# A change to a kernel

A Trainium2 kernel in raw Bass. Each change is traced through the code before it is run; then its result is given, and at the end why.

## The inputs

From the reference program:

~~~python
D_MODEL = 2048
BATCH = 1
SEQ = 256
DEPTH = 1
HEAD_DIM = 128
Q_BLOCK = 128
NEG = -1e30
FORCE = 1e9
EPS = 1e-6
MOBA_HEADS = 8
MOBA_BLOCK = 256
MOBA_TOPK = 3
MOBA_WIDTH = MOBA_HEADS * HEAD_DIM
NSA_HEADS = 8
NSA_KV_HEADS = 2
NSA_GROUP = NSA_HEADS // NSA_KV_HEADS
NSA_CMP_LEN = 32
NSA_CMP_STRIDE = 16
NSA_SLC_BLOCK = 64
NSA_TOPN = 8
NSA_WINDOW = 512
NSA_WIDTH = NSA_HEADS * HEAD_DIM
NSA_KV_WIDTH = NSA_KV_HEADS * HEAD_DIM
GLA_HEADS = 4
GLA_DK = 128
GLA_DV = 256
GLA_RANK = 16
GLA_TAU = 16.0
GLA_CHUNK = 64
GLA_KEY_WIDTH = GLA_HEADS * GLA_DK
GLA_WIDTH = GLA_HEADS * GLA_DV
N_BRANCH = 3
IN_SPLITS = (MOBA_WIDTH, MOBA_WIDTH, MOBA_WIDTH,
             NSA_WIDTH, 6 * NSA_KV_WIDTH, 3 * NSA_HEADS,
             GLA_KEY_WIDTH, GLA_KEY_WIDTH, GLA_WIDTH,
             GLA_RANK, GLA_WIDTH,
             N_BRANCH * D_MODEL)
IN_WIDTH = sum(IN_SPLITS)
MOE_GROUPS = 4
MOE_EXPERTS_PER_GROUP = 8
MOE_EXPERTS = MOE_GROUPS * MOE_EXPERTS_PER_GROUP
MOE_TOPK = 2
def setup_inputs(seed: int = 0) -> dict:
    key = jax.random.key(seed)
    ks = jax.random.split(key, 24)
    L = DEPTH
    def nrm(k, shape, scale):
        return jax.random.normal(k, shape, jnp.float32) * scale
    return {
        'x': nrm(ks[0], (BATCH, SEQ, D_MODEL), 1.0),
        'norm1_g': 1.0 + nrm(ks[1], (L, D_MODEL), 0.02),
        'w_in': nrm(ks[2], (L, D_MODEL, IN_WIDTH), D_MODEL ** -0.5),
        'nsa_cmp_pe': nrm(ks[3], (L, 2, NSA_CMP_LEN, HEAD_DIM), 0.1),
        'nsa_cmp_w1': nrm(ks[4], (L, 2, NSA_CMP_LEN * HEAD_DIM, HEAD_DIM), (NSA_CMP_LEN * HEAD_DIM) ** -0.5),
        'nsa_cmp_w2': nrm(ks[5], (L, 2, HEAD_DIM, HEAD_DIM), HEAD_DIM ** -0.5),
        'gla_wa': nrm(ks[6], (L, GLA_RANK, GLA_KEY_WIDTH), GLA_RANK ** -0.5),
        'gla_ba': nrm(ks[7], (L, GLA_KEY_WIDTH), 0.02),
        'gla_norm_g': 1.0 + nrm(ks[8], (L, GLA_DV), 0.02),
        'w_br_moba': nrm(ks[9], (L, MOBA_WIDTH, D_MODEL), MOBA_WIDTH ** -0.5),
        'w_br_nsa': nrm(ks[10], (L, NSA_WIDTH, D_MODEL), NSA_WIDTH ** -0.5),
        'w_br_gla': nrm(ks[11], (L, GLA_WIDTH, D_MODEL), GLA_WIDTH ** -0.5),
        'w_out': nrm(ks[12], (L, D_MODEL, D_MODEL), D_MODEL ** -0.5),
        'norm2_g': 1.0 + nrm(ks[13], (L, D_MODEL), 0.02),
        'router_group_w': nrm(ks[14], (L, D_MODEL, MOE_GROUPS), D_MODEL ** -0.5),
        'router_group_b': nrm(ks[15], (L, MOE_GROUPS), 0.01),
        'router_expert_w': nrm(ks[16], (L, D_MODEL, MOE_EXPERTS), D_MODEL ** -0.5),
        'router_expert_b': nrm(ks[17], (L, MOE_EXPERTS), 0.01),
        'expert_w_gate': nrm(ks[18], (L, MOE_EXPERTS, D_MODEL, MOE_FF), D_MODEL ** -0.5),
        'expert_w_up': nrm(ks[19], (L, MOE_EXPERTS, D_MODEL, MOE_FF), D_MODEL ** -0.5),
        'expert_w_down': nrm(ks[20], (L, MOE_EXPERTS, MOE_FF, D_MODEL), MOE_FF ** -0.5),
        'final_norm_g': 1.0 + nrm(ks[21], (D_MODEL,), 0.02),
    }
def setup_inputs(seed=0):
    import zlib
    import numpy as np
    out = dict(_drawn_inputs(seed))
    spreads = {}
    factors = {'gla_ba': 8.0,
     'gla_norm_g': 15.165,
     'router_group_b': 64.0,
     'router_expert_b': 24.459,
     'final_norm_g': 7.653,
     'nsa_cmp_pe': 5.072,
     'norm2_g': 3.544}
    for name, (base, spread) in spreads.items():
        noise = np.random.default_rng([zlib.crc32(name.encode()), seed]).standard_normal(out[name].shape)
        drawn = base * np.exp(spread * noise) if base else spread * noise
        out[name] = __import__('jax').numpy.asarray(drawn.astype(out[name].dtype))
    for name, factor in factors.items():
        out[name] = (out[name] * factor).astype(out[name].dtype)
    return out
~~~

## The kernel

This version passes the check below. Parts that the changes do not touch are left out, as marked.

~~~python
from contextlib import ExitStack
import concourse.bass as bass
from concourse import mybir
from concourse.alu_op_type import AluOpType as ALU
F32 = mybir.dt.float32
F32R = mybir.dt.float32r
I32 = mybir.dt.int32
ACT = mybir.ActivationFunctionType
AX_X = mybir.AxisListType.X
P = 128
T = 256
TT = T // P
D = 2048
KT = D // P
HD = 128
SCALE = HD ** -0.5
NEG = -1e30
EPS = 1e-6
TAU = 16.0
CMP_LEN, CMP_STRIDE = 32, 16
NCMP = (T - CMP_LEN) // CMP_STRIDE + 1
MH = NH = 8
KVH = 2
GH, GDV = 4, 256
LEVELS = 8
NE, GROUPS = 32, 4
EPG = NE // GROUPS
FF = 512
FT = FF // P
SLOTS = 64
NPAIR = NE // 2
W = 512
C_MQ, C_MK, C_MV, C_NQ, C_NKV = 0, 1024, 2048, 3072, 4096
C_NG = C_NKV + 1536
C_GQ = C_NG + 24
C_GK = C_GQ + 512
C_GV = C_GK + 512
C_GA = C_GV + 1024
C_GG = C_GA + 16
C_MG = C_GG + 1024
UK, CW = 8, 256
USIZE = UK * CW
N_CG = D // CW
FM_COLS = ([C_GQ, C_GQ + CW, C_GK, C_GK + CW] + [C_MQ + CW * i for i in range(8)]
           + [C_NQ + CW * i for i in range(4)]
           + [C_NKV, C_NKV + CW, C_NKV + 2 * CW, C_NKV + 4 * CW])
TM_COLS = ([C_MV + CW * i for i in range(4)] + [C_GV + CW * i for i in range(4)]
           + [C_NKV + 3 * CW, C_NKV + 5 * CW] + [C_GG + CW * i for i in range(4)])
N_FM, N_TM = len(FM_COLS), len(TM_COLS)
N_GROUP = N_FM + N_TM
G_LOOP = 15
TM_KS, TM_VW, TM_GG = 8, 9, 10
CMP_AFTER = 10
N_CMPU = 4
U_TM = 2 * N_FM
U_MG = U_TM + 2 * N_TM
U_WO = U_MG + 9 * N_CG
U_END = U_WO + 2 * N_CG
U_CMP = U_TM + 2 * CMP_AFTER
B_GQ, B_GK, B_MQ, B_MK, B_NQ, B_KCMP, B_VCMP, B_KSLC, B_KWIN = 0, 4, 8, 16, 24, 32, 34, 36, 38
BRANCH_ORDER = (0, 2, 1)
def load_of(u):
    return u + min(max(u - U_CMP, 0), N_CMPU)
UNITS = MH + 2 * NH
def unit_of(u):
    return ("moba", u) if u < MH else (("slc", "win")[(u - MH) % 2], (u - MH) // 2)
# ... lines 67 to 69 left out
    def attention(first, end):
        i = count[0]
        if i >= end + 2:
            return
        if i - 2 >= first:
            steps.append(("V", i - 2))
        if first <= i - 1 < end:
            steps.append(("T", i - 1))
        if i < end:
            steps.append(("S", i))
        count[0] += 1
# ... lines 81 to 123 left out
def build(nc, x, norm1_g, w_in, cmp_pe, cmp_w1, cmp_w2, gla_wa, gla_ba, gla_norm_g, w_br_moba, w_br_nsa,
          w_br_gla, w_out, norm2_g, rg_w, rg_b, re_w, re_b, e_gate, e_up, e_down, final_g, out):
    SCHED = schedule()
    with ExitStack() as ctx:
        def sb(name, shape, dt=F32):
            return ctx.enter_context(nc.sbuf_tensor(name, shape, dt))
        def sem(name):
            return ctx.enter_context(nc.semaphore(name))
# ... lines 132 to 135 left out
        SLAB = AR0 + 40960
        base_bytes = (nc.sbuf_base + 31) // 32 * 32
        sb("slab", [P, SLAB])
        def r32(name, a, n):
            return nc.alloc_sbuf_tensor_at(name, [P, n], F32R, offset=base_bytes + 4 * a)
        ps = ctx.enter_context(nc.psum_tensor("ps", [P, 8, 512], F32))
        buffers = {}
        def at(a, n, parts=P):
            skip = a % 8
            if (a, n) not in buffers:
                buffers[a, n] = nc.alloc_sbuf_tensor_at(f"at{a}_{n}", [P, skip + n], F32,
                                                        offset=base_bytes + 4 * (a - skip))
            return buffers[a, n][0:parts, skip:skip + n]
        def ar(a, n, parts=P):
            return at(AR0 + a, n, parts)
        def sm(a, n, parts=P):
            return at(SM0 + a, n, parts)
# ... lines 153 to 220 left out
        npass_f = sm(5832, 4)
        npass_i = npass_f[:, 0:1].bitcast(I32)
# ... lines 223 to 227 left out
        Gb = sm(5120, 256).rearrange("p (a s) -> p a s", a=TT)
        STb = sm(5376, 256)
        iota = sm(5632, SLOTS)
        posm = sm(5696, 64).rearrange("p (a e) -> p a e", a=TT)
        wgt = sm(5760, 64).rearrange("p (a e) -> p a e", a=TT)
        g2b = ar(FM0, D)
        squares, ss2p = sm(5068, CW), sm(5456, TT * N_CG).rearrange("p (a g) -> p a g", a=TT)
        h2T = sm(0, KT * T).rearrange("p (k t) -> p k t", k=KT)
        rw = sm(4096, KT * 36).rearrange("p (k n) -> p k n", k=KT)
        tri, ones = sm(4672, P), sm(4800, P)
        rbb = sm(4928, 36)
        jm = sm(4964, NE)
        lg = sm(4996, 72).rearrange("p (a n) -> p a n", a=TT)
        em = sm(5068, 64).rearrange("p (a n) -> p a n", a=TT)
        oh1 = sm(5132, 64).rearrange("p (a n) -> p a n", a=TT)
        t64 = sm(5196, 64).rearrange("p (a n) -> p a n", a=TT)
        oh2 = sm(5260, 64).rearrange("p (a n) -> p a n", a=TT)
        goh = sm(5324, 8).rearrange("p (a n) -> p a n", a=TT)
        t8 = sm(5332, 8).rearrange("p (a n) -> p a n", a=TT)
        rs = sm(5340, 40).rearrange("p (i a) -> p i a", a=TT)
        M = sm(5380, 64).rearrange("p (a n) -> p a n", a=TT)
        UN = KT * W
        unit_g = [ar(u * UN, UN // 2).rearrange("p (j f) -> p j f", j=8) for u in range(4)]
        unit_u = [ar(u * UN + UN // 2, UN // 2).rearrange("p (j f) -> p j f", j=8) for u in range(4)]
        wd = ar(4 * UN, UN).rearrange("p (j n) -> p j n", j=FT)
        wd_last = ar(2 * UN, UN).rearrange("p (j n) -> p j n", j=FT)
        gfb = ar(3 * UN, D)
        ssfp = sm(0, TT * 4).rearrange("p (a c) -> p a c", a=TT)
        s_x = [sem(f"s_x{t}") for t in range(TT)]
# ... lines 257 to 282 left out
        s_re, s_rex, s_M, s_pos, s_route = sem("s_re"), sem("s_rex"), sem("s_M"), sem("s_pos"), sem("s_route")
# ... lines 284 to 287 left out
        s_G, s_Sm, s_tr, s_silu, s_mid, s_ST, s_STc = (
            sem(n) for n in ("s_G", "s_Sm", "s_tr", "s_silu", "s_mid", "s_ST", "s_STc"))
        s_dn, s_osb, s_sc, s_add = sem("s_dn"), sem("s_osb"), sem("s_sc"), sem("s_add")
# ... lines 291 to 301 left out
        def slot_of(u):
            return u % 3
        block = ctx.enter_context(nc.Block())
        @block.sync
        def _(sp):
# ... lines 307 to 313 left out
            def load_unit(slot, src):
                sp.dma_start(raw[:, slot], src).then_inc(s_raw[slot], 16)
            def win_unit(col, half):
                return win_v[:, UK * half:UK * half + UK, col]
# ... lines 318 to 342 left out
            for u in range(U_CMP + 1 + N_CMPU, U_MG):
# ... lines 344 to 346 left out
                else:
                    sp.wait_ge(s_lo, u - 2 if u > U_CMP + 2 + N_CMPU else u - 1)
                load_unit(load_of(u) % 3, win_unit(slice(col, col + CW), u % 2))
            for bi, branch in enumerate(BRANCH_ORDER):
# ... lines 351 to 373 left out
            def load_gate(u, e, h):
                sp.dma_start(unit_g[u], gate_v[bass.ds(e, 1), :, 8 * h:8 * h + 8].rearrange(
                    "e p j f -> (e p) j f")).then_inc(s_u[u], 16)
            def load_up(u, e, h):
                sp.dma_start(unit_u[u], up_v[bass.ds(e, 1), :, 8 * h:8 * h + 8].rearrange(
                    "e p j f -> (e p) j f")).then_inc(s_u[u], 16)
            def load_gu(u, e, h):
                load_gate(u, e, h)
                load_up(u, e, h)
            def load_down(e, par, to):
                for h in range(2):
                    sp.dma_start(to[:, 2 * h:2 * h + 2], down_v[bass.ds(e, 1), :, 2 * h:2 * h + 2].rearrange(
                        "e p j n -> (e p) j n")).then_inc(s_wd[par], 16)
            load_down(0, 0, wd)
            load_up(2, 0, 0)
            sp.wait_ge(s_lo, U_END)
            load_up(1, 1, 1)
            sp.wait_ge(s_use, U_END)
            load_gu(3, 0, 1)
            sp.wait_ge(s_hg, N_CG)
            load_gate(2, 0, 0)
            load_gu(0, 1, 0)
            load_gate(1, 1, 1)
            sp.wait_ge(s_route, 1)
            npass = sp.value_load(npass_i[0:1, 0:1], min_val=1, max_val=T // SLOTS)
            def rest_of(n, e0):
                for q in range(2):
                    for h in range(2):
                        sp.wait_ge(s_gu0 if h == 0 else s_gu, n + q + 1)
                        load_gu((2, 0)[q] + h, e0 + 2 + q, h)
                    sp.wait_ge(s_dn, n + q + 1)
                    load_down(e0 + 1 + q, 1 - q, wd)
            with sp.Fori(0, NE // 2 - 1) as i:
                rest_of(2 * i, 2 * i)
            sp.wait_ge(s_gu, NE - 1)
            load_down(NE - 1, 1, wd_last)
            with sp.If(npass > 1):
                with sp.Fori(1, npass) as q:
                    base = q * NE
                    sp.wait_ge(s_gu, base - 1)
                    load_gu(3, 0, 1)
                    sp.wait_ge(s_dn, base - 1)
                    load_down(0, 0, wd)
                    for h in range(2):
                        sp.wait_ge(s_gu, base)
                        load_gu(h, 1, h)
                    sp.wait_ge(s_dn, base)
                    load_gu(2, 0, 0)
                    with sp.Fori(0, NE // 2 - 1) as i:
                        rest_of(base + 2 * i, 2 * i)
                    sp.wait_ge(s_gu, base + (NE - 1))
                    load_down(NE - 1, 1, wd_last)
            sp.wait_ge(s_gu, npass * NE)
            sp.dma_start(gfb, final_g.partition_broadcast(P)).then_inc(s_gf, 16)
            for t in range(TT):
                for h in range(2):
                    sp.wait_ge(s_y1, 2 * t + h + 1)
                    sp.dma_start(out_v[t][:, h * (D // 2):(h + 1) * (D // 2)],
                                 h2[:, t, h * (D // 2):(h + 1) * (D // 2)]).then_inc(s_out, 16)
            sp.wait_ge(s_out, 32 * TT)
        @block.gpsimd
        def _(pool):
            done = [0]
            def link(ins):
                done[0] += 1
                ins.then_inc(s_pl, 1)
                pool.wait_ge(s_pl, done[0])
# ... lines 441 to 454 left out
            for lv in range(LEVELS - 1):
                H = 1 << lv
# ... lines 457 to 472 left out
        N_MASKS = 1 + 2 * TT + LEVELS - 1
        @block.tensor
        def _(pe):
# ... lines 476 to 491 left out
            def mm3(o, ah, al, bh, bl, start, stop):
                mm(o, ah, bh, start=start, stop=False)
                mm(o, ah, bl, start=False, stop=False)
                return mm(o, al, bh, start=False, stop=stop)
# ... lines 496 to 498 left out
            last.then_inc(s_smp, 1)
            def fm_unit(slot, bank, half, ah=None, al=None, whole=False):
                ah = hThi if ah is None else ah
                al = hTlo if al is None else al
                for b in range(2):
                    for k in range(UK):
                        kk = UK * half + k
                        o = ps[:, bank, b * T:b * T + T]
                        q = slice(b * P, b * P + P)
                        last = mm3(o, whi[:, slot, k, q], wlo[:, slot, k, q], ah[:, kk], al[:, kk],
                                   b == 0 and k == 0 and half == 0,
                                   b == 1 and k == UK - 1 and (half == 1 or whole))
                return last.then_inc(s_use, 1)
            def tm_unit(slot, bank, half, ah, al):
                for t in range(TT):
                    for k in range(UK):
                        kk = UK * half + k
                        q = slice(t * P, t * P + P)
                        last = mm3(ps[:, bank, t * CW:t * CW + CW], ah[:, kk, q], al[:, kk, q],
                                   whi[:, slot, k], wlo[:, slot, k],
                                   t == 0 and k == 0 and half == 0, t == 1 and k == UK - 1 and half == 1)
                return last.then_inc(s_use, 1)
            def fm_group_half(g, gi, half):
                pe.wait_ge(s_lo, g * 2 + (half + 1))
                if half == 0 and not (isinstance(g, int) and g < 3):
                    pe.wait_ge(s_ev, g - 2)
                fm_unit((2 * gi + half) % 3, gi % 3, half)
# ... lines 526 to 552 left out
            def turn(u):
                kind, h = unit_of(u)
                pe.wait_ge(s_P, u + 1)
                for b in range(3):
                    last = nc.tensor.transpose(ps[:, 7, b * P:b * P + P], aP[u % 2][:, b * P:b * P + P], ident)
                if kind == "slc":
                    for t in range(TT):
                        last = nc.tensor.transpose(ps[0:NCMP, 5, t * P:t * P + P], cP[h % 2][:, t], ident)
                last.then_inc(s_T, 1)
# ... lines 562 to 587 left out
            def gla_values(h):
                if h == 0:
                    pe.wait_ge(s_gA, 9)
                    pe.wait_ge(s_ev, N_FM + 8)
                else:
                    pe.wait_ge(s_gcp, h)
                vh = gv[:, :, h * GDV:(h + 1) * GDV]
                mm(ps[:, 5, 0:GDV], gA[:, 0, h], vh[:, 0], start=True, stop=True)
                mm(ps[:, 5, GDV:2 * GDV], gAoff[:, h], vh[:, 0], start=True, stop=False)
                mm(ps[:, 5, GDV:2 * GDV], gA[:, 1, h], vh[:, 1], start=False, stop=True).then_inc(s_gpv, 1)
            def level(lv):
                pe.wait_ge(s_gG, lv + 1)
# ... lines 600 to 610 left out
            def mg_unit(u, slot, s, part, oh, ol):
                pe.wait_ge(s_lo, u + 1)
                if part < 2:
                    fm_unit(slot, 2 * s, part)
                else:
                    v8 = "p (b t) -> p b t"
                    fm_unit(slot, 2 * s + 1, 0, oh[:, :].rearrange(v8, t=T), ol[:, :].rearrange(v8, t=T), whole=True)
            for step in SCHED:
# ... lines 619 to 641 left out
                elif step[0] == "tm":
                    _, g, half = step
                    G = N_FM + g
# ... lines 645 to 704 left out
                def gate_step(m, s):
                    pe.wait_ge(s_mrg, m - 1)
                    for part in range(3):
                        mg_unit(m * 3 + (U_MG + part), slot_of(U_MG + part), s, part, ohi[bi], olo[bi])
# ... lines 709 to 716 left out
            def turn_x2(g):
                pe.wait_ge(s_hg, g + 1)
                if g >= 2:
                    pe.wait_ge(s_h2A, g - 1)
                for k in (2 * g, 2 * g + 1):
                    for t in range(TT):
                        last = nc.tensor.transpose(ps[:, 4 + g % 2, (k % 2) * T + t * P:(k % 2) * T + t * P + P],
                                                   h2[:, t, k * P:k * P + P], ident)
                last.then_inc(s_h2t, 1)
            def logits(g):
                if g == 0:
                    pe.wait_ge(s_rw, 64)
                pe.wait_ge(s_h2A, g + 1)
                for t in range(TT):
                    for k in (2 * g, 2 * g + 1):
                        last = mm(ps[:, 6 + t, 0:36], h2T[:, k, t * P:t * P + P], rw[:, k, :],
                                  start=k == 0, stop=k == KT - 1)
                if g == N_CG - 1:
                    last.then_inc(s_lgt, 1)
# ... lines 736 to 753 left out
            mm(ps[:, 1, 2 * NE:3 * NE], ones, M[:, 0], start=True, stop=False)
            mm(ps[:, 1, 2 * NE:3 * NE], ones, M[:, 1], start=False, stop=True).then_inc(s_pos, 1)
            pe.wait_ge(s_h2, TT)
            pe.wait_ge(s_route, 1)
            npass = pe.value_load(npass_i[0:1, 0:1], min_val=1, max_val=T // SLOTS)
            def gather(m, half):
                for k in range(8 * half, 8 * half + 8):
                    o = ps[:, 2 + k // 4, (k % 4) * P:(k % 4 + 1) * P]
                    for t in range(TT):
                        last = mm(o, h2[:, t, :].rearrange("p (c k) -> p k c", k=KT)[:, k], Gb[:, t],
                                  start=t == 0, stop=t == TT - 1)
                last.then_inc(s_xg, 1)
            def scatter(m, t):
                if t == 0:
                    pe.wait_ge(s_osb, m * 2 + 2)
                for c in range(4):
                    if t == 1:
                        pe.wait_ge(s_add, m * 8 + (c + 9))
                    mm(ps[:, 2 + c, :], STb[:, t * P:t * P + P], osb[:, c * W:c * W + W],
                       start=True, stop=True).then_inc(s_sc, 1)
            def gate_up(n, par, uses, m):
                for h in range(2):
                    u = (2, 0)[par] + h
                    pe.wait_ge(s_u[u], uses * 32 + 32)
                    if h == 0 and par == 0:
                        pe.wait_ge(s_xgA, m + 1)
                        pe.wait_ge(s_xgD, m + 1)
                        pe.wait_ge(s_STc, m + 1)
                    for j in range(8):
                        k = 8 * h + j
                        xk = xgT[:, k, par * SLOTS:par * SLOTS + SLOTS]
                        mm(ps[0:SLOTS, 0, :], xk, unit_g[u][:, j], start=k == 0, stop=k == KT - 1)
                        a = mm(ps[SLOTS:P, 0, :], xk, unit_u[u][:, j], start=k == 0, stop=k == KT - 1)
                    a.then_inc(s_gu0 if h == 0 else s_gu, 1)
            def turn_gate_up(n):
                pe.wait_ge(s_gus, n + 1)
                for j in range(FT):
                    a = nc.tensor.transpose(ps[:, 1, j * P:j * P + P],
                                            gusb.rearrange("p (c j) -> p j c", j=FT)[:, j], ident)
                a.then_inc(s_tr, 1)
            def down(n, m, par, w):
                pe.wait_ge(s_mid, n + 1)
                pe.wait_ge(s_wd[par], m * 32 + 32)
                for c in range(2):
                    for j in range(FT):
                        mm(ps[0:SLOTS, 6 + c, :], hmid[:, j], w[:, j, c * W:c * W + W],
                           start=j == 0, stop=j == FT - 1)
                        a = mm(ps[SLOTS:P, 6 + c, :], hmid[:, j], w[:, j, 1024 + c * W:1024 + c * W + W],
                               start=j == 0, stop=j == FT - 1)
                a.then_inc(s_dn, 1)
            def pair(m, uses, first, last_of_pass):
                n = m * 2
                gate_up(n, 0, uses, m)
                if not first:
                    scatter(m - 1, 0)
                turn_gate_up(n)
                if not first:
                    scatter(m - 1, 1)
                down(n, m, 0, wd)
                gate_up(n + 1, 1, uses, m)
                if not last_of_pass:
                    pe.wait_ge(s_G, m + 2)
                    pe.wait_ge(s_add, m * 8 + 8)
                    gather(m + 1, 0)
                turn_gate_up(n + 1)
                if not last_of_pass:
                    gather(m + 1, 1)
                pe.wait_ge(s_Sm, m + 1)
                for t in range(TT):
                    a = nc.tensor.transpose(ps[:, 0, t * P:t * P + P], Sb[:, t], ident)
                a.then_inc(s_ST, 1)
                pe.wait_ge(s_osb, n + 1)
                down(n + 1, m, 1, wd_last if last_of_pass else wd)
            with pe.Fori(0, npass) as q:
                base = q * NPAIR
                pe.wait_ge(s_G, base + 1)
                pe.wait_ge(s_add, q * (8 * NPAIR) + 8)
                for half in range(2):
                    gather(base, half)
# ... lines 833 to 839 left out
        def _(act):
            done = [0]
            def link(ins):
                done[0] += 1
                ins.then_inc(s_act, 1)
                act.wait_ge(s_act, done[0])
            A = nc.scalar.activation
# ... lines 847 to 856 left out
            for i in range(KT // 2):
# ... lines 858 to 860 left out
                ins.then_inc(s_hhi, 1)
            def high_part(u, slot, rslot, uses):
                act.wait_ge(s_raw[rslot], uses * 16 + 16)
                if not (isinstance(u, int) and u < 3):
                    act.wait_ge(s_use, u - 2)
                A(whi[:, slot], raw[:, rslot], ACT.Copy).then_inc(s_hi, 1)
            def high_part_at(u):
                high_part(u, u % 3, load_of(u) % 3, load_of(u) // 3)
            def evac_fm(g, gi):
                act.wait_ge(s_use, g * 2 + 2)
                A(fm_flat[:, bass.ds(g * 512, 512)], ps[:, gi, :], ACT.Copy).then_inc(s_ev, 1)
            high_part_at(0)
            high_part_at(1)
# ... lines 874 to 887 left out
            for step in SCHED:
# ... lines 889 to 907 left out
                elif step[0] == "tm" and step[2] == 1:
                    g = step[1]
                    G = N_FM + g
# ... lines 911 to 913 left out
                    A(dst[:, :, c * CW:c * CW + CW], ps[:, G % 3, :].rearrange("p (a n) -> p a n", a=TT),
                      ACT.Silu if g >= TM_GG else ACT.Copy).then_inc(s_ev, 1)
                elif step[0] == "cmp1":
                    if step[1] == N_CMPU - 1:
# ... lines 918 to 963 left out
                elif step[0] == "osplit":
# ... lines 965 to 967 left out
                    else:
                        act.wait_ge(s_O, MH if b == 0 else MH + NH)
                    if b == 2:
                        act.wait_ge(s_use, U_MG + 3 * N_CG)
# ... lines 972 to 993 left out
            def square_group(g):
                act.wait_ge(s_x2, g + 1)
                for t in range(TT):
                    if g + t >= 1:
                        act.wait_ge(s_ss2p, 2 * g + t)
                    A(squares, xs[:, t, g * CW:g * CW + CW], ACT.Square, accum_out=ss2p[:, t, g:g + 1]
                      ).then_inc(s_ss2p, 1)
            def copy_h2T(g):
                act.wait_ge(s_h2t, g + 1)
                A(h2T[:, 2 * g:2 * g + 2, :].rearrange("p k t -> p (k t)"), ps[:, 4 + g % 2, :], ACT.Copy
                  ).then_inc(s_h2A, 1)
# ... lines 1005 to 1021 left out
            A(t8, t8, ACT.Exp)
            A(rs[:, 5], rs[:, 5], ACT.Exp).then_inc(s_rex, 1)
            act.wait_ge(s_route, 1)
            npass = act.value_load(npass_i[0:1, 0:1], min_val=1, max_val=T // SLOTS)
            def copy_xg(m):
                act.wait_ge(s_xg, m * 2 + 1)
                A(xgT[:, 0:8].rearrange("p k s -> p (k s)"), ps[:, 2:4, :].rearrange("p a n -> p (a n)"),
                  ACT.Copy).then_inc(s_xgA, 1)
            def copy_gu(n):
                act.wait_ge(s_gu, n + 1)
                A(gusb, ps[:, 0, :], ACT.Copy).then_inc(s_gus, 1)
            def silu(n):
                act.wait_ge(s_tr, n + 1)
                tr = ps[:, 1, :].rearrange("p (j two s) -> p j two s", two=2, s=SLOTS)
                A(hmid, tr[:, :, 0], ACT.Silu).then_inc(s_silu, 1)
            def copy_out(n, par):
                act.wait_ge(s_dn, n + 1)
                o = osb[par * SLOTS:par * SLOTS + SLOTS]
                A(o[:, 0:1024], ps[0:SLOTS, 6:8, :].rearrange("p a n -> p (a n)"), ACT.Copy)
                A(o[:, 1024:D], ps[SLOTS:P, 6:8, :].rearrange("p a n -> p (a n)"), ACT.Copy).then_inc(s_osb, 1)
            def pair(m, last_of_pass):
                n = m * 2
                copy_gu(n)
                silu(n)
                copy_out(n, 0)
                copy_gu(n + 1)
                if not last_of_pass:
                    copy_xg(m + 1)
                silu(n + 1)
                act.wait_ge(s_ST, m + 1)
                A(STb, ps[:, 0, 0:T], ACT.Copy).then_inc(s_STc, 1)
                copy_out(n + 1, 1)
            with act.Fori(0, npass) as q:
# ... lines 1055 to 1059 left out
            for t in range(TT):
                for c in range(4):
                    act.wait_ge(s_add, npass * (8 * NPAIR) + (4 * t + c + 1))
                    q = slice(c * W, c * W + W)
                    A(h2[:, t, q], xs[:, t, q], ACT.Square, accum_out=ssfp[:, t, c:c + 1]).then_inc(s_ssfp, 1)
# ... lines 1065 to 1067 left out
        def _(dve):
            done = [0]
            v = nc.vector
            def link(ins):
                done[0] += 1
                ins.then_inc(s_dve, 1)
                dve.wait_ge(s_dve, done[0])
            def rms_scale(ss, r, width, s_in, s_out, s_root, n, inputs=None, s_ready=None):
                dve.wait_ge(s_in, inputs or n)
                v.tensor_scalar(ss[:, n:2 * n], ss[:, 0:n], 1.0 / width, EPS, ALU.mult, ALU.add).then_inc(s_out, 1)
                dve.wait_ge(s_root, 1)
                ins = v.reciprocal(r[:, n:2 * n], r[:, 0:n])
                if s_ready is None:
                    link(ins)
                else:
                    ins.then_inc(s_ready, 1)
                    dve.wait_ge(s_ready, 1)
            rms_scale(ssx, rx, D, s_ssx, s_ms, s_sq, TT)
            for t in range(TT):
                v.tensor_scalar(xn[:, t, :], xs[:, t, :], rx[:, 2 + t:3 + t], None, ALU.mult).then_inc(s_xn, 1)
            dve.wait_ge(s_wsh, 1)
            v.tensor_tensor(wsm_lo, wsm, wsm_hi.bitcast(F32), ALU.subtract).then_inc(s_wsl, 1)
# ... lines 1090 to 1097 left out
            def rest(u, slot, rslot):
                dve.wait_ge(s_hi, u + 1)
                v.tensor_tensor(wlo[:, slot], raw[:, rslot], whi[:, slot].bitcast(F32), ALU.subtract).then_inc(s_lo, 1)
            def rest_at(u):
                rest(u, u % 3, load_of(u) % 3)
            for u in range(2 * G_LOOP // 5 + 2):
                rest_at(u)
            with dve.Fori(1, G_LOOP // 3) as j:
                for i in range(2, 8):
                    rest(j * 6 + i, i % 3, i % 3)
            def halves(ap, H):
                w4 = ap.rearrange("p (n two r) -> p n two r", two=2, r=H)
                return w4[:, :, 0, :], w4[:, :, 1, :]
            qflat, kflat = fm_flat[:, 0:1024], fm_flat[:, 1024:2048]
            def level_diffs(lv):
                H = 1 << lv
                b0, b1 = halves(gb, H)
                ref = b0[:, :, H - 1:H].to_broadcast([P, 1024 // (2 * H), H])
                d0, d1 = halves(gd, H)
                v.tensor_tensor(d0, ref, b0, ALU.subtract)
                v.tensor_tensor(d1, b1, ref, ALU.subtract).then_inc(s_gD, 1)
            def level_product(lv):
                H = 1 << lv
                dve.wait_ge(s_gE, lv + 1)
                d0, d1 = halves(gd, H)
                o0, o1 = halves(gG[lv % 2], H)
                if lv >= 2:
                    dve.wait_ge(s_lv, lv)
                v.tensor_tensor(o0, d0, halves(kflat, H)[0], ALU.mult)
                v.scalar_tensor_tensor(out=o1, in0=d1, scalar=SCALE, in1=halves(qflat, H)[1],
                                       op0=ALU.mult, op1=ALU.mult).then_inc(s_gG, 1)
            for step in SCHED:
# ... lines 1130 to 1133 left out
                if step[0] == "z":
# ... lines 1135 to 1139 left out
                    v.scalar_tensor_tensor(out=gG[0], in0=gd, scalar=-1.0, in1=gd, op0=ALU.mult,
                                           op1=ALU.max).then_inc(s_y, 1)
                    link(v.tensor_scalar(gG[1], gd, 0.0, None, ALU.min))
                    dve.wait_ge(s_ln, 1)
# ... lines 1144 to 1176 left out
                elif step[0] == "flat":
# ... lines 1178 to 1186 left out
                    v.tensor_reduce(out=stack, in_=ident.rearrange("p (j n) -> p n j", n=32), axis=AX_X,
                                    op=ALU.add).then_inc(s_flat, 1)
                elif step[0] == "S":
                    u = step[1]
# ... lines 1191 to 1231 left out
                elif step[0] == "gms":
                    dve.wait_ge(s_gsq, GH)
                    v.tensor_scalar(ssg, ssg, 1.0 / GDV, EPS, ALU.mult, ALU.add).then_inc(s_gms, 1)
                    dve.wait_ge(s_grt, 1)
                    link(v.reciprocal(rg, rg))
# ... lines 1237 to 1258 left out
            for bi in (1, 2):
                with dve.Fori(bi * (N_CG // 2), (bi + 1) * (N_CG // 2)) as j:
                    for s in range(2):
# ... lines 1262 to 1268 left out
                        dve.wait_ge(s_tmp, m - (N_CG - 1))
                        v.tensor_tensor(merged_flat[:, q], merged_flat[:, q], sg[s], ALU.add).then_inc(s_mrg, 1)
                        if bi == 2:
                            dve.wait_ge(s_mhi, m - (2 * N_CG - 1))
                            v.tensor_tensor(merged_lo[:, q], merged_flat[:, q], merged_hi[:, q].bitcast(F32),
                                            ALU.subtract).then_inc(s_mlo, 1)
            def add_out(g):
                dve.wait_ge(s_use, U_WO + 2 * g + 2)
                q = slice(g * CW, g * CW + CW)
                v.tensor_tensor(xs[:, :, q], xs[:, :, q], ps[:, g % 3, :].rearrange("p (a n) -> p a n", a=TT), ALU.add
                                ).then_inc(s_x2, 1)
                if g == 0:
                    dve.wait_ge(s_g2, 16)
                dve.wait_ge(s_x2, g + 1)
                v.tensor_tensor(h2[:, :, q], xs[:, :, q], g2b[:, q].unsqueeze(1).to_broadcast([P, TT, CW]), ALU.mult
                                ).then_inc(s_hg, 1)
# ... lines 1285 to 1291 left out
            dve.wait_ge(s_ss2p, TT * N_CG)
            v.tensor_reduce(ss2[:, 0:TT], ss2p, AX_X, ALU.add).then_inc(s_ss2, 1)
            rms_scale(ss2, r2, D, s_ss2, s_ms2, s_sq2, TT, 1, s_r2)
            def bc(ap, n):
                return ap.unsqueeze(2).to_broadcast([P, TT, n])
            def first_max(vals, mxv, mnv, tmp, oh, n):
                link(v.tensor_reduce(mxv, vals, AX_X, ALU.max))
                link(v.tensor_tensor(oh, vals, bc(mxv, n), ALU.is_equal))
                link(v.tensor_tensor(tmp, oh, jm[:, 0:n].unsqueeze(1).to_broadcast([P, TT, n]), ALU.mult))
                link(v.tensor_reduce(mnv, tmp, AX_X, ALU.min))
                link(v.tensor_tensor(oh, tmp, bc(mnv, n), ALU.is_equal))
            dve.wait_ge(s_lgt, 1)
            dve.wait_ge(s_rc, 4)
            for t in range(TT):
                ins = v.scalar_tensor_tensor(out=lg[:, t], in0=ps[:, 6 + t, 0:36], scalar=r2[:, 2 + t:3 + t], in1=rbb,
                                             op0=ALU.mult, op1=ALU.add)
            link(ins)
            gl, el = lg[:, :, 0:GROUPS], lg[:, :, GROUPS:36]
            first_max(gl, rs[:, 0], rs[:, 1], t8, goh, GROUPS)
            link(v.tensor_tensor(t8, gl, bc(rs[:, 0], GROUPS), ALU.subtract))
            gx = [goh[:, t].unsqueeze(2).to_broadcast([P, GROUPS, EPG]) for t in range(TT)]
            for t in range(TT):
                ins = v.tensor_tensor(em[:, t].rearrange("p (g e) -> p g e", g=GROUPS),
# ... lines 1315 to 1317 left out
            for t in range(TT):
                ins = v.tensor_tensor(em[:, t].rearrange("p (g e) -> p g e", g=GROUPS),
                                      em[:, t].rearrange("p (g e) -> p g e", g=GROUPS),
                                      oh1[:, t, 0:GROUPS].unsqueeze(2).to_broadcast([P, GROUPS, EPG]), ALU.add)
            link(ins)
            first_max(em, rs[:, 2], rs[:, 3], t64, oh1, NE)
            link(v.scalar_tensor_tensor(out=em, in0=oh1, scalar=10 * NEG, in1=em, op0=ALU.mult, op1=ALU.add))
            first_max(em, rs[:, 4], rs[:, 3], t64, oh2, NE)
            link(v.tensor_tensor(M, oh1, oh2, ALU.add))
            v.tensor_copy(M, M).then_inc(s_M, 1)
            v.tensor_tensor(rs[:, 5], rs[:, 4], rs[:, 2], ALU.subtract).then_inc(s_re, 1)
            dve.wait_ge(s_rex, 1)
            link(v.tensor_reduce(rs[:, 6], t8, AX_X, ALU.add))
            link(v.tensor_scalar(rs[:, 7], rs[:, 5], 1.0, None, ALU.add))
            link(v.tensor_tensor(rs[:, 6], rs[:, 6], rs[:, 7], ALU.mult))
            link(v.reciprocal(rs[:, 8], rs[:, 6]))
            link(v.tensor_tensor(rs[:, 9], rs[:, 8], rs[:, 5], ALU.mult))
            link(v.tensor_tensor(oh1, oh1, bc(rs[:, 8], NE), ALU.mult))
            link(v.tensor_tensor(oh2, oh2, bc(rs[:, 9], NE), ALU.mult))
            link(v.tensor_tensor(wgt, oh1, oh2, ALU.add))
            dve.wait_ge(s_pos, 1)
            link(v.tensor_scalar(t64, M, -1.0, 1e6, ALU.add, ALU.mult))
            link(v.tensor_tensor(posm, ps[:, 1, 0:2 * NE].rearrange("p (a e) -> p a e", a=TT), t64, ALU.add))
            link(v.tensor_reduce(rs[:, 10, 0:1], ps[:, 1, 2 * NE:3 * NE], AX_X, ALU.max))
            link(v.tensor_scalar(rs[:, 11, 0:1], rs[:, 10, 0:1], float(SLOTS), 1.0, ALU.is_gt, ALU.add))
            for k in range(2, T // SLOTS):
                link(v.tensor_scalar(rs[:, 12, 0:1], rs[:, 10, 0:1], float(SLOTS * k), None, ALU.is_gt))
                link(v.tensor_tensor(rs[:, 11, 0:1], rs[:, 11, 0:1], rs[:, 12, 0:1], ALU.add))
            v.tensor_copy(npass_i, rs[:, 11, 0:1]).then_inc(s_route, 1)
            v.memset(npass_f[:, 1:2], 0.0).then_inc(s_add, 8)
            v.memset(npass_f[:, 2:3], 0.0).then_inc(s_STc, 1)
            dve.wait_ge(s_route, 1)
            npass = dve.value_load(npass_i[0:1, 0:1], min_val=1, max_val=T // SLOTS)
            def make_g(e):
                for par in range(2):
                    for t in range(TT):
                        ins = v.tensor_scalar(Gb[:, t, par * SLOTS:par * SLOTS + SLOTS], iota,
                                              posm[:, t, bass.ds(e + par, 1)], None, ALU.is_equal)
                ins.then_inc(s_G, 1)
            def make_s(e):
                for par in range(2):
                    for t in range(TT):
                        ins = v.tensor_scalar(Sb[:, t, par * SLOTS:par * SLOTS + SLOTS], iota,
                                              posm[:, t, bass.ds(e + par, 1)], wgt[:, t, bass.ds(e + par, 1)],
                                              ALU.is_equal, ALU.mult)
                ins.then_inc(s_Sm, 1)
            def copy_xg(m):
                dve.wait_ge(s_xg, m * 2 + 2)
                v.tensor_copy(xgT[:, 8:16].rearrange("p k s -> p (k s)"),
                              ps[:, 4:6, :].rearrange("p a n -> p (a n)")).then_inc(s_xgD, 1)
            def middle(n):
                dve.wait_ge(s_silu, n + 1)
                tr = ps[:, 1, :].rearrange("p (j two s) -> p j two s", two=2, s=SLOTS)
                v.tensor_tensor(hmid, hmid, tr[:, :, 1], ALU.mult).then_inc(s_mid, 1)
            def adds(m, t):
                for c in range(4):
                    dve.wait_ge(s_sc, m * 8 + (4 * t + c + 1))
                    xc = xs[:, t, c * W:c * W + W]
                    v.tensor_tensor(xc, xc, ps[:, 2 + c, :], ALU.add).then_inc(s_add, 1)
            def pair(m, e, first, last_of_pass):
                n = m * 2
                if not last_of_pass:
                    make_g(e + 2)
                if not first:
                    adds(m - 1, 0)
                middle(n)
                if not first:
                    adds(m - 1, 1)
                middle(n + 1)
                if not last_of_pass:
                    copy_xg(m + 1)
                    dve.wait_ge(s_ST, m + 1)
                    make_s(e + 2)
            with dve.Fori(0, npass) as q:
                base = q * NPAIR
                make_g(0)
                make_s(0)
                copy_xg(base)
                pair(base, 0, True, False)
                with dve.Fori(1, NPAIR - 1) as i:
                    pair(base + i, i * 2, False, False)
                pair(base + (NPAIR - 1), NE - 2, False, True)
                for t in range(TT):
                    adds(base + (NPAIR - 1), t)
                v.tensor_scalar(posm, posm, -float(SLOTS), None, ALU.add).then_inc(s_M, 1)
                dve.wait_ge(s_M, q + 2)
            dve.wait_ge(s_ssfp, TT * 4)
            v.tensor_reduce(ss2[:, 0:TT], ssfp, AX_X, ALU.add).then_inc(s_ssf, 1)
            rms_scale(ss2, r2, D, s_ssf, s_msf, s_sqf, TT, 1)
            dve.wait_ge(s_gf, 16)
            for t in range(TT):
                for h in range(2):
                    q = slice(h * (D // 2), (h + 1) * (D // 2))
                    v.scalar_tensor_tensor(out=h2[:, t, q], in0=xs[:, t, q], scalar=r2[:, 2 + t:3 + t], in1=gfb[:, q],
                                           op0=ALU.mult, op1=ALU.mult).then_inc(s_y1, 1)
_INS = ['x', 'norm1_g', 'w_in', 'nsa_cmp_pe', 'nsa_cmp_w1', 'nsa_cmp_w2', 'gla_wa', 'gla_ba', 'gla_norm_g',
        'w_br_moba', 'w_br_nsa', 'w_br_gla', 'w_out', 'norm2_g', 'router_group_w', 'router_group_b',
        'router_expert_w', 'router_expert_b', 'expert_w_gate', 'expert_w_up', 'expert_w_down', 'final_norm_g']
_OUTS = [((1, 256, 2048), 'float32')]
def kernel(**inputs):
# ... lines 1418 to 1423 left out
    for name in _INS:
        a = _np.ascontiguousarray(inputs[name])
        arrays[f"in_{name}_dram"] = a
        args.append(nc.dram_tensor(f"in_{name}_dram", a.shape, _mybir.dt.from_np(a.dtype), kind="ExternalInput").ap())
    for i, (shape, dtype) in enumerate(_OUTS):
        dt = _mybir.dt.from_np(_np.dtype(dtype))
        args.append(nc.dram_tensor(f"out_{i}_dram", shape, dt, kind="ExternalOutput").ap())
# ... lines 1431 to 1434 left out
~~~

## The check

Each version is built for the chip and then run in the instruction-level simulator with its race detector on. The run must end, and the outputs must be finite and agree with the reference within bounds. A version can fail by a data race, a semaphore race, a deadlock, NaN or inf, wrong values, a read of memory that it has not written, or a refusal by the build. The simulator fills memory that was never written with NaN and refuses most reads of bytes that still belong to an earlier tile.

## Change 1, to the kernel above

~~~diff
--- before.py
+++ after.py
@@ -396,15 +396,20 @@
             load_gate(1, 1, 1)
             sp.wait_ge(s_route, 1)
             npass = sp.value_load(npass_i[0:1, 0:1], min_val=1, max_val=T // SLOTS)
-            def rest_of(n, e0):
+            def rest_of(n, e0, last=False):
                 for q in range(2):
                     for h in range(2):
+                        if last and q == 1 and h == 1:
+                            sp.wait_ge(s_dn, n + 2)
+                            load_down(e0 + 2, 0, wd)
                         sp.wait_ge(s_gu0 if h == 0 else s_gu, n + q + 1)
                         load_gu((2, 0)[q] + h, e0 + 2 + q, h)
-                    sp.wait_ge(s_dn, n + q + 1)
-                    load_down(e0 + 1 + q, 1 - q, wd)
-            with sp.Fori(0, NE // 2 - 1) as i:
+                    if not (last and q == 1):
+                        sp.wait_ge(s_dn, n + q + 1)
+                        load_down(e0 + 1 + q, 1 - q, wd)
+            with sp.Fori(0, NPAIR - 2) as i:
                 rest_of(2 * i, 2 * i)
+            rest_of(NE - 4, NE - 4, last=True)
             sp.wait_ge(s_gu, NE - 1)
             load_down(NE - 1, 1, wd_last)
             with sp.If(npass > 1):
@@ -419,8 +424,9 @@
                         load_gu(h, 1, h)
                     sp.wait_ge(s_dn, base)
                     load_gu(2, 0, 0)
-                    with sp.Fori(0, NE // 2 - 1) as i:
+                    with sp.Fori(0, NPAIR - 2) as i:
                         rest_of(base + 2 * i, 2 * i)
+                    rest_of(base + (NE - 4), NE - 4, last=True)
                     sp.wait_ge(s_gu, base + (NE - 1))
                     load_down(NE - 1, 1, wd_last)
             sp.wait_ge(s_gu, npass * NE)
@@ -771,8 +777,8 @@
                         pe.wait_ge(s_add, m * 8 + (c + 9))
                     mm(ps[:, 2 + c, :], STb[:, t * P:t * P + P], osb[:, c * W:c * W + W],
                        start=True, stop=True).then_inc(s_sc, 1)
-            def gate_up(n, par, uses, m):
-                for h in range(2):
+            def gate_up(n, par, uses, m, halves=(0, 1)):
+                for h in halves:
                     u = (2, 0)[par] + h
                     pe.wait_ge(s_u[u], uses * 32 + 32)
                     if h == 0 and par == 0:
@@ -809,8 +815,10 @@
                 turn_gate_up(n)
                 if not first:
                     scatter(m - 1, 1)
+                if last_of_pass:
+                    gate_up(n + 1, 1, uses, m, halves=(0,))
                 down(n, m, 0, wd)
-                gate_up(n + 1, 1, uses, m)
+                gate_up(n + 1, 1, uses, m, halves=(1,) if last_of_pass else (0, 1))
                 if not last_of_pass:
                     pe.wait_ge(s_G, m + 2)
                     pe.wait_ge(s_add, m * 8 + 8)
@@ -1300,6 +1308,12 @@
                 link(v.tensor_tensor(tmp, oh, jm[:, 0:n].unsqueeze(1).to_broadcast([P, TT, n]), ALU.mult))
                 link(v.tensor_reduce(mnv, tmp, AX_X, ALU.min))
                 link(v.tensor_tensor(oh, tmp, bc(mnv, n), ALU.is_equal))
+            def make_g(e):
+                for par in range(2):
+                    for t in range(TT):
+                        ins = v.tensor_scalar(Gb[:, t, par * SLOTS:par * SLOTS + SLOTS], iota,
+                                              posm[:, t, bass.ds(e + par, 1)], None, ALU.is_equal)
+                ins.then_inc(s_G, 1)
             dve.wait_ge(s_lgt, 1)
             dve.wait_ge(s_rc, 4)
             for t in range(TT):
@@ -1326,6 +1340,18 @@
             link(v.tensor_tensor(M, oh1, oh2, ALU.add))
             v.tensor_copy(M, M).then_inc(s_M, 1)
             v.tensor_tensor(rs[:, 5], rs[:, 4], rs[:, 2], ALU.subtract).then_inc(s_re, 1)
+            dve.wait_ge(s_pos, 1)
+            link(v.tensor_scalar(t64, M, -1.0, 1e6, ALU.add, ALU.mult))
+            link(v.tensor_tensor(posm, ps[:, 1, 0:2 * NE].rearrange("p (a e) -> p a e", a=TT), t64, ALU.add))
+            v.memset(npass_f[:, 1:2], 0.0).then_inc(s_add, 8)
+            v.memset(npass_f[:, 2:3], 0.0).then_inc(s_STc, 1)
+            make_g(0)
+            link(v.tensor_reduce(rs[:, 10, 0:1], ps[:, 1, 2 * NE:3 * NE], AX_X, ALU.max))
+            link(v.tensor_scalar(rs[:, 11, 0:1], rs[:, 10, 0:1], float(SLOTS), 1.0, ALU.is_gt, ALU.add))
+            for k in range(2, T // SLOTS):
+                link(v.tensor_scalar(rs[:, 12, 0:1], rs[:, 10, 0:1], float(SLOTS * k), None, ALU.is_gt))
+                link(v.tensor_tensor(rs[:, 11, 0:1], rs[:, 11, 0:1], rs[:, 12, 0:1], ALU.add))
+            v.tensor_copy(npass_i, rs[:, 11, 0:1]).then_inc(s_route, 1)
             dve.wait_ge(s_rex, 1)
             link(v.tensor_reduce(rs[:, 6], t8, AX_X, ALU.add))
             link(v.tensor_scalar(rs[:, 7], rs[:, 5], 1.0, None, ALU.add))
@@ -1335,25 +1361,8 @@
             link(v.tensor_tensor(oh1, oh1, bc(rs[:, 8], NE), ALU.mult))
             link(v.tensor_tensor(oh2, oh2, bc(rs[:, 9], NE), ALU.mult))
             link(v.tensor_tensor(wgt, oh1, oh2, ALU.add))
-            dve.wait_ge(s_pos, 1)
-            link(v.tensor_scalar(t64, M, -1.0, 1e6, ALU.add, ALU.mult))
-            link(v.tensor_tensor(posm, ps[:, 1, 0:2 * NE].rearrange("p (a e) -> p a e", a=TT), t64, ALU.add))
-            link(v.tensor_reduce(rs[:, 10, 0:1], ps[:, 1, 2 * NE:3 * NE], AX_X, ALU.max))
-            link(v.tensor_scalar(rs[:, 11, 0:1], rs[:, 10, 0:1], float(SLOTS), 1.0, ALU.is_gt, ALU.add))
-            for k in range(2, T // SLOTS):
-                link(v.tensor_scalar(rs[:, 12, 0:1], rs[:, 10, 0:1], float(SLOTS * k), None, ALU.is_gt))
-                link(v.tensor_tensor(rs[:, 11, 0:1], rs[:, 11, 0:1], rs[:, 12, 0:1], ALU.add))
-            v.tensor_copy(npass_i, rs[:, 11, 0:1]).then_inc(s_route, 1)
-            v.memset(npass_f[:, 1:2], 0.0).then_inc(s_add, 8)
-            v.memset(npass_f[:, 2:3], 0.0).then_inc(s_STc, 1)
             dve.wait_ge(s_route, 1)
             npass = dve.value_load(npass_i[0:1, 0:1], min_val=1, max_val=T // SLOTS)
-            def make_g(e):
-                for par in range(2):
-                    for t in range(TT):
-                        ins = v.tensor_scalar(Gb[:, t, par * SLOTS:par * SLOTS + SLOTS], iota,
-                                              posm[:, t, bass.ds(e + par, 1)], None, ALU.is_equal)
-                ins.then_inc(s_G, 1)
             def make_s(e):
                 for par in range(2):
                     for t in range(TT):
@@ -1390,7 +1399,6 @@
                     make_s(e + 2)
             with dve.Fori(0, npass) as q:
                 base = q * NPAIR
-                make_g(0)
                 make_s(0)
                 copy_xg(base)
                 pair(base, 0, True, False)
@@ -1401,6 +1409,7 @@
                     adds(base + (NPAIR - 1), t)
                 v.tensor_scalar(posm, posm, -float(SLOTS), None, ALU.add).then_inc(s_M, 1)
                 dve.wait_ge(s_M, q + 2)
+                make_g(0)
             dve.wait_ge(s_ssfp, TT * 4)
             v.tensor_reduce(ss2[:, 0:TT], ssfp, AX_X, ALU.add).then_inc(s_ssf, 1)
             rms_scale(ss2, r2, D, s_ssf, s_msf, s_sqf, TT, 1)
~~~

### Trace

1. The diff, hunk by hunk.
 - SP `rest_of` gains `last`. In that case `load_down(e0 + 2, 0, wd)` goes ahead of `load_gu(1, ...)`. The loops shrink to `Fori(0, NPAIR - 2)` plus one peeled call, in the first pass and in the later passes. Touched: `wd`, units 0 to 3, `s_wd`, `s_u`, `s_dn`, `s_gu`, `s_gu0`.
 - PE `gate_up` gains `halves`. In the last pair of a pass, half 0 of the odd expert goes before `down(n, m, 0, wd)`. Touched: PSUM bank 0, `s_u[0]`, `s_gu0`.
 - DVE `make_g` is defined earlier.
 - DVE: the `s_pos` block, the `s_add` and `s_STc` memsets, `make_g(0)` and the pass count move ahead of `dve.wait_ge(s_rex, 1)`. Touched: `t64`, `posm`, `Gb`, `rs`, `npass_i`, `s_G`, `s_route`.
 - DVE: the old copies are removed. `make_g(0)` leaves the top of the pass loop and is added at its end.

2. SP trip counts. The old loop ran i = 0..14, ending in `rest_of(28, 28)`. The new loop runs i = 0..13, and the peeled call is `rest_of(NE - 4, NE - 4)`, also 28. Its q = 0 loads units 2 and 3 for expert 30 and `wd` for expert 29. Its q = 1 loads unit 0 for 31, then `wd` for 30, then unit 1 for 31. No load is lost or doubled. The later passes use `base + 28` with e0 = 28, the same shape.

3. Does the earlier `wd` load overwrite live weights? It waits `s_dn >= n + 2` = 30, and `down(29)` brings `s_dn` to 30, so expert 29 has been consumed. Unit 1 still waits `s_gu >= 30`, the end of `gate_up(29)`. `wd_last` occupies unit 2's bytes and still waits `s_gu >= 31`, the end of `gate_up(30)`. Closed.

4. Can the PE order deadlock against SP? For m = 15 the PE needs units 2 and 3, then unit 0, then `wd`, then unit 1. SP issues them in that same order, and its waits (`s_gu0 >= 30`, `s_dn >= 30`, `s_gu >= 30`) all belong to expert 29, which is already behind the PE. Closed.

5. Does early half 0 of expert 31 overwrite bank 0 while ACT reads expert 30 from it? `gate_up(31, halves=(0,))` follows `turn_gate_up(30)`, which waits `s_gus >= 31`, and `copy_gu(30)` raises that after reading `ps[:, 0, :]`. `down(30)` writes banks 6 and 7, so the group left open in bank 0 keeps its written bits. `start=k == 0` falls in half 0 and `stop` in half 1. Closed.

6. The moved `s_pos` block. `t64` is last read inside `first_max(em, ..., t64, oh2, NE)`, which is linked, so rewriting it early is harmless. `M` is complete, and `posm` at sm 5696..5759 is clear of the scratch. `s_pos` comes from the PE after `M`; part of that PE code is left out. The bank 1 reads follow that wait.

7. What bytes does the early `make_g(0)` write? `Gb = sm(5120, 256)` covers words 5120..5375 per partition. The printed scratch inside that range:
 - `oh1` 5132..5195
 - `t64` 5196..5259
 - `oh2` 5260..5323
 - `goh` 5324..5331
 - `t8` 5332..5339
 - `rs` 5340..5379, except its last four words

 All are `sm` offsets from the same `SM0`, so these are the same physical bytes.

8. Are those still live at the new place? After it come `dve.wait_ge(s_rex, 1)`, then `v.tensor_reduce(rs[:, 6], t8, ...)`, uses of `rs[:, 5]`, and `oh1` and `oh2` multiplied into `wgt`. All four are live. In the old order `make_g(0)` came after `wgt`, so the overlay was safe.

9. Is ACT ordered with `make_g(0)`? ACT runs `A(t8, t8, ACT.Exp)` and `A(rs[:, 5], rs[:, 5], ACT.Exp).then_inc(s_rex, 1)`. `rs[:, 5]` is words 5350..5351. The second Exp reads what DVE produced with `.then_inc(s_re, 1)`. DVE then waits only `s_pos` before `make_g(0)` writes 5332..5339 and 5350..5351; its wait for `s_rex` comes later. The printed edges therefore leave ACT's reads and writes unordered with DVE's writes to the same words. The PE lines before the `s_pos` matmuls are left out; only an `s_rex` wait there would order this pair.

10. A second pair does not rest on those lines. The PE waits `s_route`, then `s_G >= 1`, then `s_add >= 8`, and gathers from `Gb[:, t]`. All three are raised before DVE's remaining routing work. After `s_route`, DVE writes `rs[:, 6]` to `rs[:, 9]` (words 5352..5359), `oh1` and `oh2`, all inside `Gb`. The PE's reads have no wait for those writes; `s_h2` cannot be traced to them from the printed lines. In the old order `s_G` was raised after them.

11. A third fault lies on DVE alone. `make_g` raises `s_G` without a DVE wait, and the next instruction writes `rs[:, 10, 0:1]` at word 5360, inside `Gb`. The Trainium skill's Vector engine page warns that the DRAIN does not make same-engine dependences safe for reads after writes. Even in strict order, `oh1` and `oh2` would hold slot matches, so `wgt` would be wrong, and `Gb` would be damaged by the later writes.

12. The added `make_g(0)` at the end of a pass follows `dve.wait_ge(s_M, q + 2)`, so `posm` is updated first. The last gather of the pass has completed by then, through `copy_xg` and the final `adds`. The `s_G` count stays base + 1 for the next pass, and one extra increment after the last pass meets no wait. Closed.

13. Weighing. The SP and PE reordering holds. The hoisted `make_g(0)` writes a buffer overlaid on live routing scratch: ACT's exponentials and the PE's gather touch those words with no ordering wait on the printed lines. Wrong values would follow as well, but unordered accesses are met first under a race detector. The forecast is a data race.

Verdict before the run: it fails with a data race (chance of passing: 3 in 100).

### Result

The version failed with a data race.

~~~text
RaceCondition: Single-core race (core 0)
WRITE(at13440_256_130) without proper synchronization with prior op WRITE(at13652_8_150) which is Activation instruction #399, but this WRITE is only synchronized with Activation instructions through #396.
Prior Instruction I-8198 : ACT Activation wait:S[s_re]>=1 out=[dt.float32@at13652_8_150_set+4:[[12, 128], [1, 8]]] in=[dt.float32@at13652_8_150_set+4:[[12, 128], [1, 8]], 0, 1, 0] func=ActivationFunctionType.Exp 
Current Instruction I-9329 : DVE TensorScalarPtr out=[dt.float32@at13440_256_130_set+192:[[256, 128], [1, 64]]] in=[dt.float32@at13952_64_132_set:[[64, 128], [1, 64]], dt.float32@at14016_64_133_set+33:[[64, 128], [1, 1]]] op0=AluOpType.is_equal reverse0=False op1=AluOpType.bypass reverse1=False apply_transpose=False is_tensor_scalar_addr=False is_scalar_tensor_tensor=False is_tensor_tensor_scan=False negate_second_output=False  update:S[s_G]++1
~~~

## Trying a fix

Step 9 found this: I-9329, the hoisted `make_g(0)`, writes words of `t8` while ACT's Exp #399 (I-8198) lacks an ordering; DVE is synchronized only through #396. Moving that call behind linked `wgt` supplies `s_rex` and also cures steps 10 and 11.

~~~diff
--- before.py
+++ after.py
@@ -1346,5 +1346,4 @@
             v.memset(npass_f[:, 1:2], 0.0).then_inc(s_add, 8)
             v.memset(npass_f[:, 2:3], 0.0).then_inc(s_STc, 1)
-            make_g(0)
             link(v.tensor_reduce(rs[:, 10, 0:1], ps[:, 1, 2 * NE:3 * NE], AX_X, ALU.max))
             link(v.tensor_scalar(rs[:, 11, 0:1], rs[:, 10, 0:1], float(SLOTS), 1.0, ALU.is_gt, ALU.add))
@@ -1362,4 +1361,5 @@
             link(v.tensor_tensor(oh2, oh2, bc(rs[:, 9], NE), ALU.mult))
             link(v.tensor_tensor(wgt, oh1, oh2, ALU.add))
+            make_g(0)
             dve.wait_ge(s_route, 1)
             npass = dve.value_load(npass_i[0:1, 0:1], min_val=1, max_val=T // SLOTS)
~~~

After `wgt` is linked, every routing value under `Gb` has been consumed, and DVE has passed `s_rex`. The PE cannot gather before `s_G`, so the early `s_route` exposes no half-made buffer. One `make_g(0)` still precedes each pass, so the counts hold. The remaining risk is the SP and PE reordering, which the first error may have hidden; its printed waits cover units, `wd` and bank 0. A pass is likely. Chance of passing: 90 in 100.

The patched version passed the check.

The pass confirms the order cure: the first `make_g(0)` now follows `s_rex` and the linked `wgt`, though the patched version was not run on a chip. It gives up the early `s_G`, so the first gather again waits for the routing weights. The early `s_route` and the SP and PE reordering stay, passed together but not tested alone. Giving the routing scratch words outside `Gb` would keep the hoist.

## Why change 1 failed

The rule, from the Trainium skill's architecture overview, is that engines are ordered only by semaphores. Before the change, `make_g(0)` came after `s_rex` and after the linked `wgt`, which protected the overlay of `Gb` on the routing scratch. A chip would compute wrong values: even in favourable timing, the early `make_g(0)` destroys `oh1` and `oh2` before `wgt` is formed (not run).

The trace in hindsight. Steps 7 to 9 decided it, and the pair in step 9 is the reported one. Step 9 overstates "DVE then waits only `s_pos`": each `link` also waits on `s_dve`, though neither orders ACT's Exp. Step 7's list of scratch inside `Gb` omits the last 12 words of `em`, 5120..5131, and words 5120..5323 of `squares`. Both are dead by then: the uses of `em` are linked, and DVE has waited for `s_ss2p`.

Step 9 left open the PE lines before `s_pos`; the message settles that they do not order the pair. The failing run stopped before the faults of steps 10 and 11 could show. The page that step 11 cites speaks of reads after writes, while the pair it names, `Gb` and `rs[:, 10, 0:1]`, is a write after a write. The patched version has neither fault, because the last routing writes into `Gb`'s words are linked before `make_g(0)`. Step 10's `s_h2` rested on left-out lines.

To carry over. When a write is hoisted above a wait, list every buffer overlaid on its bytes and check that each one's last reader and writer, on every engine, still comes before it, by a semaphore at least where it runs on another engine.
